# A change to a kernel

A Trainium2 kernel in Tile. Each change is traced through the code before it is run; then its result is given, and at the end why.

## The inputs

From the reference program:

~~~python
D_MODEL = 1024
BATCH = 1
SEQ = 512
DEPTH = 2
N_SUB = 3
HALF_STEP = 0.5
D_FF = 2816
CONV_WIDTH = 4
EPS = 1e-6
LRU_WIDTH = D_MODEL
LRU_HEADS = 8
LRU_BLOCK = LRU_WIDTH // LRU_HEADS
LRU_C = 8.0
SSD_WIDTH = D_MODEL
SSD_HEADDIM = 64
SSD_HEADS = SSD_WIDTH // SSD_HEADDIM
SSD_GROUPS = 2
SSD_STATE = 128
SSD_CHUNK = 128
SSD_CONV_DIM = SSD_WIDTH + 2 * SSD_GROUPS * SSD_STATE
HYB_SPLITS = (LRU_WIDTH, 2 * LRU_WIDTH, 2 * LRU_WIDTH + SSD_WIDTH, 2 * LRU_WIDTH + SSD_WIDTH + SSD_CONV_DIM)
HYB_IN = HYB_SPLITS[-1] + SSD_HEADS
HYB_OUT = LRU_WIDTH + SSD_WIDTH
MLSTM_WIDTH = 2 * D_MODEL
MLSTM_HEADS = 4
MLSTM_HEADDIM = MLSTM_WIDTH // MLSTM_HEADS
MLSTM_QKV_BLOCK = 4
MLSTM_CHUNK = 64
N_EVEN = (DEPTH + 1) // 2
N_ODD = DEPTH // 2
DEPTH_2 = 1
HEAD_DIM = 64
ATTN_GROUPS = ((128, 1), (512, 4), (2048, 16))
ATTN_HEADS_PER_GROUP = 4
ATTN_HEADS = ATTN_HEADS_PER_GROUP * len(ATTN_GROUPS)
ATTN_WIDTH = ATTN_HEADS * HEAD_DIM
ATTN_BLOCK = 128
ROPE_THETA = 500000.0
def setup_inputs(seed=0):
    out = dict(first_inputs(seed))
    for name, value in second_inputs(seed + 1).items():
        if name != "x":
            out[name + "_2"] = value
    return out
def setup_inputs(seed=0):
    import zlib
    import numpy as np
    out = dict(_drawn_inputs(seed))
    spreads = {}
    factors = {'lru_ba': 8.0,
     'lru_bx': 8.0,
     'ssd_conv_b': 2.992,
     'ssd_d': 3.202,
     'mlstm_conv_b': 3.139,
     'mlstm_norm_g': 2.741,
     'mlstm_skip': 4.074,
     'norm_mix_post_2': 3.839,
     'norm_ffn_pre_2': 3.513,
     'norm_ffn_post_2': 4.148,
     'iclr_a0_2': 5.989,
     'gn_w_2': 4.386,
     'gn_b_2': 8.0}
    for name, (base, spread) in spreads.items():
        noise = np.random.default_rng([zlib.crc32(name.encode()), seed]).standard_normal(out[name].shape)
        drawn = base * np.exp(spread * noise) if base else spread * noise
        out[name] = __import__('jax').numpy.asarray(drawn.astype(out[name].dtype))
    for name, factor in factors.items():
        out[name] = (out[name] * factor).astype(out[name].dtype)
    return out
~~~

## The kernel

This version passes the check below. Parts that the changes do not touch are left out, as marked.

~~~python
import math
from collections import deque
from contextlib import ExitStack, contextmanager
import numpy as np
import concourse.bacc as bacc
import concourse.bass as bass
import concourse.tile as tile
from concourse import mybir
from concourse.bass_utils import run_bass_kernel_spmd
F32 = mybir.dt.float32
F32R = mybir.dt.float32r
I32 = mybir.dt.int32
AF = mybir.ActivationFunctionType
OP = mybir.AluOpType
PSUM = bass.MemoryType.PSUM
T = 512
NEG = -1e30
def blocks(w, c=128):
    k, n = w.shape
    return np.ascontiguousarray(w.reshape(k // 128, 128, n // c, c).transpose(2, 1, 0, 3))
def cols(v):
    v = np.asarray(v)
    return v.reshape(-1, 128).T
def adat(w):
    return np.ascontiguousarray(w.T).reshape(-1, 8, 128, 1024)
def rows(v, n=128):
    o = np.zeros((n, 1), np.float32)
    o[:len(v), 0] = v
    return o
VEC = [
# ... lines 31 to 36 left out
VOFF = {}
# ... lines 38 to 41 left out
NVEC = _n
def layout(I):
    I = {k: np.asarray(v) for k, v in I.items()}
    A = {}
    A["x"] = np.ascontiguousarray(I["x"][0].T.reshape(8, 128, T).transpose(1, 0, 2))
    A["c"] = I["c"]
    V = dict(norm_g=cols(I["norm_g"]), ada_b0=cols(I["ada_b"][0]), ada_b1=cols(I["ada_b"][1]),
# ... lines 49 to 62 left out
    inv[:, :16] = np.tile((500000.0 ** (-np.arange(8) * 2.0 / 16)).astype(np.float32), 2)
# ... lines 64 to 96 left out
ALL = slice(0, T)
HALF = (slice(0, T // 2), slice(T // 2, T))
FEW, SOME, MANY = (3, 3, 2), (3, 4, 3), (3, 5, 5)
BANKS = dict(mm=2, ax=3)
class Slots:
    def __init__(s, net, st, name, n, space=None, side=None):
        s.name, s.n, s.space, s.side = name, n, space, side
        s.base = net.pool(st, name, 1, space, side)
        s.top = ExitStack()
        st.enter_context(s.top)
        s.rest, s.turn = {}, {}
    def more(s, net, n):
        s.top.close()
        s.rest = n
        s.pool = net.pool(s.top, s.name + "x", 1, s.space, s.side) if any(n.values()) else None
    def tile(s, tag, shape, dt):
        n, m = s.n.get(tag, 0), s.rest.get(tag, 0)
        k = s.turn.get(tag, 0) % (n + m)
        s.turn[tag] = k + 1
        if k < n:
            return s.base.tile(shape, dt, tag=tag, name=tag, bufs=n)
        return s.pool.tile(shape, dt, tag=tag + "x", name=tag, bufs=m)
class Norm:
    def __init__(s, net, pool, x, gain=None, then=None):
        s.net, s.x, s.gain, s.then = net, x, gain, then
        s.ms = [None, None]
        net.norms += 1
        s.acc = [net.t(tag=f"acc{net.norms}{i}", pool=pool, bufs=1) for i in range(1 if gain is None else 2)]
        s.n = [0, 0]
    def add(s, f, sl):
        net, nc = s.net, s.net.nc
        n = s.n[1 if sl is HALF[1] else 0] + 1
        sq = s.acc[0] if n == 1 else net.t(tag="sq")
        nc.scalar.activation(sq[:, sl], s.x[f][:, sl], AF.Square)
        if n < 8:
            if n > 1:
                nc.vector.tensor_add(s.acc[0][:, sl], s.acc[0][:, sl], sq[:, sl])
            if s.gain is not None:
                g, o = s.gain[:, f:f + 1], s.acc[1][:, sl]
                if n == 1:
                    nc.vector.tensor_scalar(o, sq[:, sl], g, None, OP.mult)
                else:
                    nc.vector.scalar_tensor_tensor(o, sq[:, sl], g, o, OP.mult, OP.add)
        for h in range(2):
            if sl is ALL or sl is HALF[h]:
                s.n[h] = n
                if n == 8:
                    s.ms[h] = net.aux()
                    w = [s.net.ones[:, :1]] + ([] if s.gain is None else [s.gain[:, f:f + 1]])
                    k = 0
                    for i, g in enumerate(w):
                        for j in range(2):
                            t = (2 * h + j) * 128
                            o = s.ms[h][:, 2 * i + j:2 * i + j + 1]
                            nc.tensor.matmul(o, s.acc[i][:, t:t + 128], s.net.ones[:, :1], start=(k == 0), stop=False,
                                             skip_group_check=True)
                            nc.tensor.matmul(o, sq[:, t:t + 128], g, start=False, stop=True, skip_group_check=True)
                            k += 1
    def finish(s, sl):
        if s.then:
            s.net.catch_up()
            s.then(s, sl)
    def scale(s, sl, eps=1e-6):
        net, vt = s.net, s.net.nc.vector
        h = HALF.index(sl)
        m = net.sm.tile([128, 2], F32, name=f"nm{h}")
        vt.tensor_scalar(m, s.ms[h][:, 0:2], 1.0 / 1024, eps, OP.mult, OP.add)
        r = net.rsqrt(m, 2)
        if s.gain is None:
            return net.spread(r, 2)
        m2 = net.col(2, f"nn{h}")
        vt.tensor_mul(m2, s.ms[h][:, 2:4], r)
        vt.tensor_mul(m2, m2, r)
        vt.tensor_scalar(m2, m2, 1.0 / 1024, eps, OP.mult, OP.add)
        r2 = net.rsqrt(m2, 2)
        vt.tensor_mul(m2, r2, r)
        one = net.col(2, f"nr{h}")
        vt.tensor_copy(one, r)
        return net.spread(m2, 2), one
class Net:
    def __init__(s, tc, st, A):
        s.tc, s.nc, s.A = tc, tc.nc, A
        nc = s.nc
        s.jobs = deque()
        s.norms = 0
        s.lane = ""
        s.const = s.pool(st, "const", 1)
        s.xp = s.pool(st, "xp", 1)
        s.hx = s.pool(st, "hx", 16)
        s.tmp = s.pool(st, "tmp", 3)
        s.sm = s.pool(st, "sm", 2)
        s.mods = s.pool(st, "mods", 1)
        s.ps, s.nbank = Slots(s, st, "ps", BANKS, PSUM), None
        s.banks()
        s.wp, s.room = Slots(s, st, "w", dict(zip(("raw", "whi", "wlo"), FEW)), side="right"), None
        s.weights(*MANY)
        s.vec = s.const.tile([128, NVEC], F32, name="vec")
        nc.sync.dma_start(s.vec, A["vec"])
        s.ones = s.const.tile([128, 128], F32, name="ones")
        nc.vector.memset(s.ones, 1.0)
        s.idn = s.const.tile([128, 128], F32, name="idn")
        nc.gpsimd.affine_select(s.idn, s.ones, pattern=[[-1, 128]], base=0, channel_multiplier=1,
                                compare_op=OP.is_equal, fill=0.0)
        s.idr = s.const.tile([128, 128], F32R, name="idr")
        nc.scalar.copy(s.idr, s.idn)
        m = s.t()[:, :128]
        nc.vector.memset(m, 0.0)
        nc.gpsimd.affine_select(m, m, pattern=[[1, 128]], base=0, channel_multiplier=-1, compare_op=OP.is_ge, fill=NEG)
        s.maskr = s.const.tile([128, 128], F32R, name="maskr")
        nc.scalar.copy(s.maskr, m)
    def pool(s, st, name, bufs, space=None, side=None):
        more = {} if space is None else dict(space=space)
        return st.enter_context(s.tc.tile_pool(name=name, bufs=bufs, side=side, reuse_waits="tile", **more))
    def v(s, name, k=0, n=None):
        o, c = VOFF[name]
        return s.vec[:, o + k:o + k + (n or 1)]
    def t(s, dt=F32, tag="tmp", pool=None, bufs=None):
        return (pool or s.tmp).tile([128, T], dt, tag=tag, name=tag, bufs=bufs)
    def col(s, n, name, p=128):
        return s.sm.tile([p, n], F32, name=name + s.lane)
    def banks(s, **n):
        n = n or dict(mm=4, ax=4)
        if s.nbank != n:
            s.nbank = n
            s.ps.more(s, {k: c - BANKS.get(k, 0) for k, c in n.items()})
    def psum(s, tag, n=T):
        return s.ps.tile(tag, [128, n], F32)
    def mm(s):
        return s.psum("mm")
    def aux(s):
        return s.psum("ch" if s.lane else "ax")
    def link(s, n=T):
        return s.psum("ch", n)
    @contextmanager
    def apart(s):
        s.lane = "c"
        yield
        s.lane = ""
    def split(s, src, pool, tag, bufs=None):
        hi, lo = s.t(F32R, tag, pool, bufs), s.t(F32R, tag, pool, bufs)
        s.nc.scalar.copy(hi, src)
        s.nc.vector.tensor_sub(lo, src, hi.bitcast(F32))
        return hi, lo
    def weights(s, raw, hi, lo):
        if s.room != (raw, hi, lo):
            s.room = raw, hi, lo
            s.wp.more(s, {k: n - m for k, n, m in zip(("raw", "whi", "wlo"), s.room, FEW)})
    def weight(s, src, small=False):
        if s.jobs and not small:
            s.jobs.popleft()()
        kc, c = src.shape[1:]
        n = kc * c
        if small:
            tile = lambda tag, dt: s.wp.base.tile([128, 128], dt, tag=tag + "s", name=tag + "s", bufs=2)
        else:
            tile = lambda tag, dt: s.wp.tile(tag, [128, 1024], dt)
        raw = tile("raw", F32)
        view = lambda t: t[:, :n].rearrange("p (k c) -> p k c", k=kc)
        s.nc.sync.dma_start(view(raw), src)
        hi, lo = tile("whi", F32R), tile("wlo", F32R)
        s.nc.scalar.copy(hi[:, :n], raw[:, :n])
        s.nc.gpsimd.tensor_sub(lo[:, :n], raw[:, :n], hi[:, :n].bitcast(F32))
        return view(hi), view(lo)
    def mm3(s, out, w, x, start, stop):
        t = s.nc.tensor
        t.matmul(out, w[0], x[0], start=start, stop=False)
        t.matmul(out, w[0], x[1], start=False, stop=False)
        t.matmul(out, w[1], x[0], start=False, stop=stop)
    def acc(s, p, w, X, sl=ALL):
        n = len(X)
        for k in range(n):
            s.mm3(p, [a[:, k] for a in w], [a[:, sl] for a in X[k]], k == 0, k == n - 1)
    def proj(s, src, X, c=128, halves=False):
        w = s.weight(src)
        p = s.mm()
        if not halves:
            s.acc(p[:c], w, X)
            return p
        n = len(X)
        for h, sl in enumerate(HALF):
            for k in range(n):
                for i, (a, b) in enumerate(((0, 0), (0, 1), (1, 0))):
                    s.nc.tensor.matmul(p[:c, sl], w[a][:, k], X[k][b][:, sl], start=(h == k == i == 0),
                                       stop=(h == 1 and k == n - 1 and i == 2), skip_group_check=True)
        return p
    def sweep(s, src, X, out, norm=None, split=4):
        m = 8 - split if norm else 8
        for f in range(m):
            out(f, s.proj(src(f), X), ALL)
            if norm:
                norm.add(f, ALL)
        if m < 8:
            w = [s.weight(src(f)) for f in range(m, 8)]
            for sl in HALF:
                for f in range(m, 8):
                    p = s.mm()[:, sl]
                    s.acc(p, w[f - m], X, sl)
                    out(f, p, sl)
                    norm.add(f, sl)
                norm.finish(sl)
    @contextmanager
    def modulation(s, *cs):
        with ExitStack() as st:
            s.ad = s.pool(st, "ad", 2)
            s.cb = []
            for i, c in enumerate(cs):
                cb = s.ad.tile([128, 1024], F32, name=f"cb{i}", bufs=1)
                s.nc.scalar.dma_start(cb, c.to_broadcast([128, 1024]))
                s.nc.scalar.activation(cb, cb, AF.Silu)
                s.cb.append(cb)
            yield
            s.catch_up()
    def catch_up(s):
        while s.jobs:
            s.jobs.popleft()()
    def ada_col(s, o, w, g, i, c=0):
        t = s.ad.tile([128, 1024], F32, name="adaw")
        s.nc.sync.dma_start(t, w[g, i])
        s.nc.vector.scalar_tensor_tensor(t, t, 1.0, s.cb[c], OP.mult, OP.mult, accum_out=o[:, i:i + 1])
    def ada(s, w, g, bias, name, last=None, c=0):
        o = s.mods.tile([128, 8], F32, name=name)
        def col(i):
            s.ada_col(o, w, g, i, c)
            if i == 7:
                s.nc.vector.tensor_add(o, o, bias)
                if last:
                    last(o)
        s.jobs += [lambda i=i: col(i) for i in range(8)]
        return o
    def mod_gate(s, l, sub):
        f = lambda gt: s.nc.vector.tensor_scalar(gt, gt, 1.0, 1.0 if sub == 1 else 0.5, OP.add, OP.mult)
        return s.ada(s.A[f"ada{l}"], 3 * sub + 2, s.v(f"ada_b{l}", 24 * sub + 16, 8), f"gt{l}{sub}", f)
    def mod_first(s, l, sub):
        b, n = f"ada_b{l}", f"{l}{sub}"
        w = s.A[f"ada{l}"]
        gain = lambda sc: s.nc.vector.scalar_tensor_tensor(sc, sc, 1.0, s.v("norm_g", 24 * l + 8 * sub, 8), OP.add, OP.mult)
        return (s.ada(w, 3 * sub, s.v(b, 24 * sub, 8), "sh" + n),
                s.ada(w, 3 * sub + 1, s.v(b, 24 * sub + 8, 8), "sc" + n, gain), s.mod_gate(l, sub))
    def mod_second(s, c):
        v = s.nc.vector
        w, out = s.A["ada2"], []
        for n, (pre, post) in enumerate((("mix_pre", "mix_post"), ("ffn_pre", "ffn_post"))):
            b = lambda i: s.v("ada_b2", 8 * (3 * n + i), 8)
            gain = lambda sc, pre=pre: v.scalar_tensor_tensor(sc, sc, 1.0, s.v(pre, 0, 8), OP.add, OP.mult)
            gate = lambda gt, post=post: v.tensor_mul(gt, gt, s.v(post, 0, 8))
            out.append((s.ada(w, 3 * n, b(0), f"sh2{n}", c=c), s.ada(w, 3 * n + 1, b(1), f"sc2{n}", gain, c),
                        s.ada(w, 3 * n + 2, b(2), f"gt2{n}", gate, c)))
        return out
    def first(s, norm, x, l, sub):
        b, w = f"ada_b{l}", s.A[f"ada{l}"]
        sh, sc = s.mods.tile([128, 8], F32, name="shf"), s.mods.tile([128, 8], F32, name="scf")
        rb = [norm.scale(sl) for sl in HALF]
        H = []
# ... lines 350 to 360 left out
    def fg2(s):
        t = s.mods.tile([128, 8], F32, name="fg2")
        s.nc.vector.tensor_mul(t, s.v("final_norm_g", 0, 8), s.v("final_norm_g", 0, 8))
        return t
    def rsqrt(s, x, n, copy=False):
        v = s.nc.vector
        if copy:
# ... lines 368 to 376 left out
        for _ in range(3):
# ... lines 378 to 381 left out
    def spread(s, r, n=4):
        rb = s.aux()[:, :128 * n]
        for j in range(n):
            s.nc.tensor.matmul(rb[:, j * 128:j * 128 + 128], r[:, j:j + 1].to_broadcast([128, 128]), s.idn,
                               start=(j == 0), stop=(j == n - 1), skip_group_check=True)
        return rb
    def square_sum(s, x):
        ms = s.aux()
        acc = None
# ... lines 391 to 401 left out
    def rms(s, x, eps=1e-6):
        ms = s.square_sum(x)
        m = s.col(4, "rms_m")
        s.nc.vector.tensor_scalar(m, ms, 1.0 / (128 * len(x)), eps, OP.mult, OP.add)
        return s.spread(s.rsqrt(m, 4))
    def modulator(s, x, g, sh, fg=None):
        H, late = [], []
        def half(norm, sl):
            if not H:
                H.extend((s.t(F32R, "hx", s.hx), s.t(F32R, "hx", s.hx)) for _ in range(8))
            rb = norm.scale(sl)
            if fg is not None:
                rb, r = rb
            for k in range(8):
                s.modulate_one(H[k], x[k], g[:, k:k + 1], sh[:, k:k + 1], rb, sl)
            if fg is not None:
                late.append((sl, r))
            if len(late) == 2:
                for sl, r in late:
                    rb = s.spread(r, 2)
# ... lines 422 to 425 left out
    def modulate_one(s, H, x, g, sh, rb, sl):
        nc = s.nc
        h, hi, lo = s.t()[:, sl], H[0][:, sl], H[1][:, sl]
        nc.vector.scalar_tensor_tensor(h, x[:, sl], g, rb, OP.mult, OP.mult)
        nc.scalar.activation(hi, h, AF.Identity, bias=sh)
        nc.vector.scalar_tensor_tensor(lo, h, sh, hi.bitcast(F32), OP.add, OP.subtract)
    def add_to(s, x, f, p, gt, sl=None):
        o = x[f] if sl is None else x[f][:, sl]
        s.nc.vector.scalar_tensor_tensor(o, p, gt[:, f:f + 1], o, OP.mult, OP.add)
    def ffn(s, x, H, wg, wu, wd, gt, norm):
        nc = s.nc
        with ExitStack() as st:
            hp = s.pool(st, "hid", 20)
            for c0 in range(0, 22, 8):
                c1 = min(c0 + 8, 22)
                hid = []
                for b in range(c0, c1):
                    pg, pu = [s.proj(w[b], H, halves=(b < 2)) for w in (wg, wu)]
                    g = s.t()
                    nc.scalar.activation(g, pg, AF.Silu)
                    nc.vector.tensor_mul(g, g, pu)
                    hid.append(s.split(g, hp, "hid"))
                n = norm(hp) if c1 == 22 else None
                s.sweep(lambda f: wd[f, :, c0:c1, :], hid, lambda f, p, sl: s.add_to(x, f, p, gt, sl), n)
        return n
    def conv(s, p, w, b, nchunk, k, bufs=3):
        nc = s.nc
        raw, acc = s.t(tag="cr", pool=s.ct, bufs=bufs), s.t(tag="ca", pool=s.ct)
        tap = lambda j: s.v(w, j * nchunk + k)
        nc.scalar.copy(raw, p)
        nc.scalar.activation(acc, p, AF.Identity, bias=s.v(b, k), scale=tap(3))
        for j in (1, 2, 3):
            nc.vector.scalar_tensor_tensor(acc[:, j:], raw[:, :T - j], tap(3 - j), acc[:, j:], OP.mult, OP.add)
        return acc, raw
    def softplus(s, out, x, t, u):
        nc = s.nc
        nc.scalar.activation(t, x, AF.Abs)
        nc.scalar.activation(t, t, AF.Exp, scale=-1.0)
        nc.vector.tensor_scalar(u, t, 1.0, None, OP.add)
        nc.vector.scalar_tensor_tensor(t, u, 1.0, t, OP.subtract, OP.subtract)
        nc.scalar.activation(u, u, AF.Ln)
        nc.vector.tensor_sub(u, u, t)
        nc.vector.scalar_tensor_tensor(out, x, 0.0, u, OP.max, OP.add)
    def hybrid(s, x, H, gt, norm):
        nc, A = s.nc, s.A
        vt, act, pe = nc.vector, nc.scalar, nc.tensor
        win = A["hin"]
        s.banks(mm=3, ax=3, ch=2)
        with ExitStack() as st:
            pers = s.pool(st, "pers", 12)
            s.ct = s.pool(st, "ct", 3)
            with ExitStack() as ss:
                keep = s.pool(ss, "keep", 1)
                pp = s.pool(ss, "pp", 2)
                y = s.ssd(H, pers, keep, pp)
            for k in range(8):
                z = s.t()
                act.activation(z, s.proj(win[16 + k], H), AF.Silu)
                vt.tensor_mul(y[k], y[k], z)
            s.banks()
            with ExitStack() as ss:
                yp = s.pool(ss, "yp", 16)
                lt = s.pool(ss, "lt", 3)
                Y = s.lru(H, yp, lt)
                for g in range(2):
                    rb = s.rms(y[4 * g:4 * g + 4])
                    for k in range(4 * g, 4 * g + 4):
                        vt.scalar_tensor_tensor(y[k], y[k], s.v("ssd_norm_g", k), rb, OP.mult, OP.mult)
                        Y.append(s.split(y[k], s.hx, "hx"))
                def out(f, w, sl):
                    p = s.mm()[:, sl]
                    for k in range(16):
                        s.mm3(p, [a[:, k % 8] for a in w[k // 8]], [a[:, sl] for a in Y[k]], k == 0, k == 15)
                    s.add_to(x, f, p, gt, sl)
                    n.add(f, sl)
                n = norm(lt)
                load = lambda f: [s.weight(A["hout"][f, :, 8 * i:8 * i + 8]) for i in (0, 1)]
                for f in range(7):
                    out(f, load(f), ALL)
                w = load(7)
                for sl in HALF:
                    out(7, w, sl)
                    n.finish(sl)
        return n
    def ssd(s, H, pers, keep, pp):
        nc, A = s.nc, s.A
        vt, act, pe = nc.vector, nc.scalar, nc.tensor
        win = A["hin"]
        conv = lambda k: s.conv(s.proj(win[24 + k], H, halves=k in (8, 9)), "ssd_conv_w", "ssd_conv_b", 12, k)[0]
        dt = s.proj(A["hdt"][0], H, 16, halves=True)
        bc = []
        for k in range(8, 12):
            c = conv(k)
            act.activation(c, c, AF.Silu)
            bc.append(s.split(c, pers, "pers"))
        dx, d1, d2, ds = [s.t(tag=g, pool=s.ct)[:16] for g in ("cr", "cr", "ca", "ca")]
        act.activation(dx, dt[:16], AF.Identity, bias=s.v("ssd_dt_bias")[:16])
        s.softplus(ds, dx, d1, d2)
        al = keep.tile([16, 1], F32, name="al")
        act.activation(al, s.v("ssd_a_log")[:16], AF.Exp)
        vt.tensor_scalar(dx, ds, al, -1.0, OP.mult, OP.mult)
        off = [0, 512, 896, 1152]
        cumh = keep.tile([16, 1280], F32R, name="cumh")
        cuml = keep.tile([16, 1280], F32R, name="cuml")
        tok = keep.tile([128, 2, 4, 16], F32, name="tok")
        pt = s.aux()
        one = d1
        vt.memset(one, 1.0)
        for i in range(4):
            n = T - 128 * i
            cum = s.t()[:16, :n]
            vt.tensor_tensor_scan(cum, one[:, :n], dx[:, 128 * i:], 0.0, OP.mult, OP.add)
            act.copy(cumh[:, off[i]:off[i] + n], cum)
            vt.tensor_sub(cuml[:, off[i]:off[i] + n], cum, cumh[:, off[i]:off[i] + n].bitcast(F32))
            pe.transpose(pt[:, i * 16:i * 16 + 16], ds[:, i * 128:i * 128 + 128], s.idn[:16, :16])
            pe.transpose(pt[:, 64 + i * 16:64 + i * 16 + 16], cum[:, :128], s.idn[:16, :16])
        flat = lambda a: a.rearrange("p a b -> p (a b)")
# ... lines 543 to 545 left out
        for g in range(2):
            c = keep.tile([128, 1280], F32, name=f"cb{g}")
            B, C = bc[g], bc[2 + g]
            for i in range(4):
                p = s.aux()
                n = T - 128 * i
                s.mm3(p[:, :n], [a[:, 128 * i:128 * i + 128] for a in B], [a[:, 128 * i:] for a in C], True, True)
                act.copy(c[:, off[i]:off[i] + n], p[:, :n])
            cb.append(c)
        xs = []
        xt = [keep.tile([128, 1024], F32, name=f"xt{i}") for i in range(4)]
# ... lines 557 to 568 left out
        for k in range(8):
            P = []
            for h in (2 * k, 2 * k + 1):
                e = pp.tile([128, 1280], F32, name="pmat")
# ... lines 573 to 590 left out
    def lru(s, H, yp, lt):
        nc, A = s.nc, s.A
        vt, act = nc.vector, nc.scalar
        win = A["hin"]
        c8, c8n, u, w = [s.sm.tile([128, 8], F32, name=n) for n in ("c8", "c8n", "c8u", "c8w")]
# ... lines 596 to 599 left out
        Y = []
        for k in range(8):
# ... lines 602 to 607 left out
            X = s.split(xc, lt, "lx", 2)
# ... lines 609 to 629 left out
    def mlstm(s, x, H, gt, norm):
        nc, A = s.nc, s.A
# ... lines 632 to 634 left out
        with ExitStack() as st:
# ... lines 636 to 638 left out
            zd, xd = dr.tile([16, 128, T], F32, name="zd"), dr.tile([8, 128, T], F32, name="xm")
            for k in range(8):
                nc.sync.dma_start(xd[k], x[k])
            bm = gp.tile([128, 32], F32, name="bm")
# ... lines 643 to 645 left out
            mq = gp.tile([128, 6, 16, 4], F32, name="mq")
            nc.sync.dma_start(mq, A["mqkv"])
            wgt = gp.tile([128, 48, 8], F32, name="wgt")
            nc.sync.dma_start(wgt, A["mgates"])
            def blockdiag(n, h):
                t = s.t()
                vt.tensor_mul(t.rearrange("p (c b o) -> p c b o", c=4, b=32),
                              mq[:, n, 4 * h:4 * h + 4].unsqueeze(2).to_broadcast([128, 4, 32, 4]),
                              bm.unsqueeze(1).unsqueeze(3).to_broadcast([128, 4, 32, 4]))
                return t
            eff = gp.tile([128, 2, 16, 8], F32, name="eff")
            pg = s.aux()
            for h in range(4):
                bd = [blockdiag(3 + n, h) for n in range(3)]
                for c in range(4):
                    k = 4 * h + c
                    w = [b[:, c * 128:c * 128 + 128] for b in bd]
                    pe.matmul(pg[:, k * 8:k * 8 + 8], w[0], wgt[:, k], start=True, stop=False, skip_group_check=True)
                    pe.matmul(pg[:, k * 8:k * 8 + 8], w[1], wgt[:, 16 + k], start=False, stop=True, skip_group_check=True)
                    pe.matmul(pg[:, 128 + k * 8:136 + k * 8], w[2], wgt[:, 32 + k], start=True, stop=True,
                              skip_group_check=True)
            vt.tensor_copy(eff.rearrange("p a b c -> p (a b c)"), pg[:, :256])
            xc, vh = [], []
            pgate = s.aux()
            with ExitStack() as ss:
                s.ct = s.pool(ss, "ct", 3)
                for k in range(16):
                    c, raw = s.conv(s.proj(up[k], H, halves=k < 4), "mlstm_conv_w", "mlstm_conv_b", 16, k, 5)
                    f = s.t(tag="ml", pool=ml)
                    act.activation(f, c, AF.Silu)
                    xc.append(f)
                    g = 32 * (k % 4)
                    pe.matmul(pgate[g:g + 8], eff[:, 0, k], f, start=(k < 4), stop=False, skip_group_check=True)
                    pe.matmul(pgate[g:g + 8], eff[:, 1, k], raw, start=False, stop=(k >= 12), skip_group_check=True)
                    if k % 4 == 0:
                        raws = []
                    raws.append(raw)
                    if k % 4 == 3:
                        bd = blockdiag(2, k // 4)
                        for i in range(4):
# ... lines 686 to 690 left out
                            a = s.col(1, "vsum")
                            act.activation(v, p, AF.Identity, accum_out=a)
                            vt.tensor_scalar(a, a, 1.0 / 512, None, OP.mult)
                            vt.tensor_scalar(v, v, a, None, OP.subtract)
                            vh.append(v)
            mp = s.pool(st, "mp", 1)
            g5 = ExitStack()
# ... lines 698 to 700 left out
            for j in range(4):
                act.copy(gs[32 * j:32 * j + 8], pgate[32 * j:32 * j + 8])
            pi, pf = s.aux(), s.aux()
            sel = gp.tile([128, 2, 4], F32, name="gsel")
# ... lines 705 to 710 left out
            G = lambda n: gq.tile([4, T], F32, name=n)
            ig, nf, sp, u, w = G("ig"), G("nf"), G("sp"), G("gu"), G("gw")
            nb = s.sm.tile([4, 1], F32, name="nb")
# ... lines 714 to 723 left out
            mh, mlo = mp.tile([4, T], F32R, name="mh"), mp.tile([4, T], F32R, name="mlo")
# ... lines 725 to 731 left out
            tok = gp.tile([128, 2, 4, 4], F32, name="mtok")
# ... lines 733 to 736 left out
            def scores(h):
# ... lines 738 to 754 left out
                P = hp.tile([128, 1280], F32, name="pk", bufs=2)
                P = [P[:, o:o + T - 128 * i] for i, o in enumerate(off)]
                selh = s.idr[:4, h:h + 1].to_broadcast([4, 128])
                for i in range(4):
                    n = T - 128 * i
                    S = s.aux()[:, :n]
# ... lines 761 to 801 left out
            def gate(a, b):
                for k in range(a, b):
                    z = s.t(tag="zg", pool=hp, bufs=2)
                    act.activation(z, s.proj(up[16 + k], H), AF.Silu)
                    act.dma_start(zd[k], z)
            Y = []
            P = scores(0)
            for h in range(4):
# ... lines 810 to 813 left out
                P = P1
# ... lines 815 to 822 left out
    def shift(s, p, mu, o):
        nc = s.nc
        t = s.t()
        nc.scalar.activation(t, p, AF.Identity, scale=s.v("shift_mu", mu))
        om = s.omu[:, mu:mu + 1]
        nc.vector.scalar_tensor_tensor(o[:, 1:], p[:, 1:], om, t[:, :T - 1], OP.mult, OP.add)
        nc.vector.tensor_scalar(o[:, :1], p[:, :1], om, None, OP.mult)
        return o
    def head_sums(s, sq):
        p = s.aux()
        for j in range(4):
            s.nc.tensor.matmul(p[:, 2 * j:2 * j + 2], sq[:, j * 128:j * 128 + 128], s.blk2, start=(j == 0), stop=(j == 3),
                               skip_group_check=True)
        return p[:, :8]
    def spread2(s, r):
        rb = s.aux()
        for j in range(4):
            for h in range(2):
                s.nc.tensor.matmul(rb[64 * h:64 * h + 64, j * 128:j * 128 + 128],
                                   r[:, 2 * j + h:2 * j + h + 1].to_broadcast([128, 64]), s.idn, start=(j == 0),
                                   stop=(j == 3), skip_group_check=True)
        return rb
    def wkv_inputs(s, c, H, LA, W, wk, bvd):
        nc, A = s.nc, s.A
        vt, act, pe = nc.vector, nc.scalar, nc.tensor
        win = A["win2"]
        K = math.exp(-0.5)
# ... lines 850 to 860 left out
        act.activation(a, pa, AF.Sigmoid, bias=s.v("iclr_a0", c))
        act.activation(G, pw, AF.Sigmoid, bias=s.v("decay_w0", c))
        vt.tensor_tensor_scan(G, s.reset, G, 0.0, OP.mult, OP.add)
        AR, BT, GA = W["AR"][:, n], W["BT"][:, n], [g[:, n] for g in W["GA"]]
# ... lines 865 to 872 left out
        act.activation(kn, k, AF.Identity, scale=s.v("k_k", c))
# ... lines 874 to 877 left out
        BK = wk.tile([128, 8, 128], F32, tag="BK", name="BK", bufs=1)
# ... lines 879 to 881 left out
        act.activation(a, a, AF.Identity, scale=s.v("k_a", c), bias=s.oka[:, c:c + 1])
# ... lines 883 to 912 left out
    def wkv_inverse(s, W, wk, dr):
        nc = s.nc
        vt, pe = nc.vector, nc.tensor
        Q = (nc.sync.dma_start, nc.scalar.dma_start)
        dma = Q[0]
        nd = dr.tile([64, 32, 32], F32, name="nd")
        td = dr.tile([64, 2, 32, 32], F32, name="td")
# ... lines 920 to 924 left out
        X = wk.tile([64, 32, 32], F32, tag="XT", name="Xt", bufs=1)
        dma(X, nd)
        nc.gpsimd.affine_select(X, X, pattern=[[1, 32], [-1, 32]], base=0, channel_multiplier=0, compare_op=OP.not_equal,
                                fill=1.0)
        tmp = wk.tile([64, 256], F32, name="Xu", bufs=1)
# ... lines 930 to 934 left out
        Xn = wk.tile([64, 32, 32], F32, tag="XN", name="Xn", bufs=1)
# ... lines 936 to 939 left out
        T1 = wk.tile([128, 2, 8, 32], F32, tag="T1", name="T1", bufs=1)
        Z = wk.tile([128, 2, 8, 32], F32, tag="Z", name="Z", bufs=1)
# ... lines 942 to 947 left out
        for p in range(2):
            G = [g[:, p] for g in W["GA"]]
# ... lines 950 to 956 left out
            for h in range(2):
                lo, hi = half(h)
                TT = G[1 - h]
# ... lines 960 to 963 left out
    def wkv_chain(s, W, wk):
# ... lines 965 to 967 left out
        AR, BT, GA, V, E = (W[k] for k in ("AR", "BT", "GA", "V", "E"))
        two = lambda a: a.rearrange("p (n t) -> p n t", n=2)
        S = None
        for i in range(8):
            UV = wk.tile([128, 2, 2, 64], F32, tag="UV", name="UV", bufs=2)
# ... lines 973 to 980 left out
            R = wk.tile([128, 2, 64], F32, tag="R", name="R", bufs=2)
# ... lines 982 to 988 left out
            if i < 7:
# ... lines 990 to 992 left out
                S1 = wk.tile([128, 2, 64], F32, tag="S", name="S", bufs=2)
# ... lines 994 to 1005 left out
            if i < 7:
                S = S1
    def wkv_out(s, c, W, wk, od):
        nc = s.nc
        vt, act = nc.vector, nc.scalar
        y = W["V"][:, c % 2].rearrange("p n t -> p (n t)")
        sq = s.t(tag="sqc", pool=wk, bufs=1)
        act.activation(sq, y, AF.Square)
        m = s.col(8, "gvar")
        vt.tensor_scalar(m, s.head_sums(sq), 1.0 / 64, 64e-5, OP.mult, OP.add)
        act.activation(y, y, AF.Identity, scale=s.v("gn_w", c))
        vt.tensor_mul(y, y, s.spread2(s.rsqrt(m, 8)))
        act.activation(y, y, AF.Identity, bias=s.v("gn_b", c))
        nc.sync.dma_start(od[c], y)
    def rope_tables(s, pool):
# ... lines 1021 to 1023 left out
        C, S = s.t(tag="rcs", pool=pool, bufs=2), s.t(tag="rcs", pool=pool, bufs=2)
# ... lines 1025 to 1041 left out
    def queries(s, H, at):
        vt, act, pe = s.nc.vector, s.nc.scalar, s.nc.tensor
        win = s.A["win2"]
        C, S = s.rope_tables(at)
        rm = at.tile([128, 128], F32, name="rm", bufs=1)
# ... lines 1047 to 1063 left out
    def attention(s, H, at, aq, qk):
        nc, A = s.nc, s.A
# ... lines 1066 to 1068 left out
        for n in range(2):
            m = s.t()[:, :128]
            vt.memset(m, 0.0)
            if n:
                v = m.rearrange("p (a b) -> p a b", b=4)
                b4 = at.tile([128, 4], F32, name="b4", bufs=1)
# ... lines 1075 to 1078 left out
            r = at.tile([128, 128], F32R, name=f"mk{n}", bufs=1)
# ... lines 1080 to 1082 left out
        for g in range(3):
            t = at.tile([128, 4, 256], F32, name="vtok", tag="vtok", bufs=3)
# ... lines 1085 to 1092 left out
        s.banks(mm=2, ax=3, ch=2, po=1)
        num, mst, lst = {}, [], []
        for g in range(3):
            ms = at.tile([128, 4, 4], F32, name="mst", tag="mst", bufs=3)
            ls = at.tile([128, 4, 4], F32, name="lst", tag="lst", bufs=3)
            mst.append(ms)
            lst.append(ls)
            for pair in range(2):
                po = s.psum("po")
                for j in (2 * pair, 2 * pair + 1):
# ... lines 1103 to 1123 left out
                    X = mybir.AxisListType.X
# ... lines 1125 to 1159 left out
        M, L = [], []
# ... lines 1161 to 1182 left out
        for pair in range(2):
            heads = at.tile([4, 128], F32, name=f"heads{pair}")
# ... lines 1185 to 1195 left out
    def mix(s, x, H, post, norm):
        nc, A = s.nc, s.A
# ... lines 1198 to 1200 left out
        s.banks(mm=3, ax=3, ch=2)
        with ExitStack() as st:
            op = s.pool(st, "op", 1)
            dr = s.pool(st, "dr2", 2, bass.MemoryType.DRAM)
            gd = dr.tile([16, 128, T], F32, name="gd", bufs=1)
            s.omu = op.tile([128, 26], F32, name="omu")
            vt.tensor_scalar(s.omu, s.v("shift_mu", 0, 26), -1.0, 1.0, OP.mult, OP.add)
            s.oka = op.tile([128, 8], F32, name="oka")
            vt.tensor_scalar(s.oka, s.v("k_a", 0, 8), -1.0, 1.0, OP.mult, OP.add)
            s.blk2 = op.tile([128, 2], F32, name="blk2")
            s.blk = op.tile([128, 128], F32, name="blk")
# ... lines 1212 to 1215 left out
            s.gmask = op.tile([128, 128], F32, name="gmask")
# ... lines 1217 to 1222 left out
            xd, bvd, od = [dr.tile([8, 128, T], F32, name=n, bufs=1) for n in ("xd", "bvd", "od")]
            for k in range(8):
                nc.sync.dma_start(xd[k], x[k])
            with ExitStack() as ss:
# ... lines 1227 to 1232 left out
                LA = s.split(la, wk, "LA", 2)
                def gates(a, b):
                    for k in range(a, b):
                        g = s.t()
                        act.activation(g, s.proj(win[44 + k], H), AF.Sigmoid)
                        act.dma_start(gd[k], g)
# ... lines 1239 to 1241 left out
                for b in range(4):
# ... lines 1243 to 1245 left out
                    W = {k: (wo if b % 2 else we).tile([128, 2] + f, F32, name=k) for k, f in
# ... lines 1247 to 1260 left out
            SG = s.split(sg, op2, "SG", 2)
            O, MR = [], []
# ... lines 1263 to 1271 left out
            with ExitStack() as ss:
                at = s.pool(ss, "at", 1)
                oa = s.attention(H, at, aq, qk)
                OR = [s.split(o, s.hx, "hx") for o in O]
# ... lines 1276 to 1281 left out
                OA = [s.split(o, op2, "oa", 4) for o in oa]
# ... lines 1283 to 1285 left out
            with ExitStack() as ss:
                mp = s.pool(ss, "mp2", 16)
                M = []
                for f in range(8):
# ... lines 1290 to 1293 left out
                    nc.gpsimd.tensor_add(g, g, MR[f])
                    M.append(s.split(g, mp, "M"))
                for k in range(8):
                    x[k] = s.t(tag="x", pool=s.xp, bufs=8)
                    nc.sync.dma_start(x[k], xd[k])
                ys = [s.t(tag="ys", pool=mp, bufs=8) for _ in range(8)]
                n = Norm(s, mp, ys, then=s.poster(x, ys, post, mp, norm))
                s.sweep(lambda f: A["wo2"][f], M, lambda f, p, sl: act.copy(ys[f][:, sl], p), n)
    def poster(s, x, ys, gg, pool, norm=None, out=None):
        m = norm(pool) if norm else None
        def half(n, sl):
            rb = n.scale(sl)
            for k in range(8):
                y = ys[k][:, sl]
                s.nc.vector.scalar_tensor_tensor(y, y, gg[:, k:k + 1], rb, OP.mult, OP.mult)
                s.nc.gpsimd.tensor_add(x[k][:, sl], x[k][:, sl], y)
                if m:
                    m.add(k, sl)
                else:
                    s.nc.sync.dma_start(out[:, k, sl], x[k][:, sl])
            if m:
                m.finish(sl)
        return half
    def relu_ffn(s, x, H, post, dst):
        nc, A = s.nc, s.A
        s.weights(*MANY)
        with ExitStack() as st:
            hp = s.pool(st, "hid2", 20)
            ys = [s.t(tag="ys", pool=hp, bufs=8) for _ in range(8)]
            def out(f, p, sl):
                if q == 0:
                    nc.scalar.copy(ys[f][:, sl], p)
                else:
                    nc.vector.tensor_add(ys[f][:, sl], ys[f][:, sl], p)
            for q in range(4):
                hid = []
                for b in range(8 * q, 8 * q + 8):
                    g = s.t()
                    nc.scalar.activation(g, s.proj(A["wf1"][b], H, halves=b < 4), AF.Relu)
                    nc.vector.tensor_mul(g, g, g)
                    hid.append(s.split(g, hp, "hid"))
                n = Norm(s, hp, ys, then=s.poster(x, ys, post, hp, out=dst)) if q == 3 else None
                s.sweep(lambda f: A["wf2"][f, :, 8 * q:8 * q + 8], hid, out, n)
def build(tc, A, out, phases="00 01 02 10 11 12 mix ffn".split()):
    nc = tc.nc
    with ExitStack() as st:
# ... lines 1340 to 1350 left out
        def follow(g, sh, fg=None, gain=None):
            then, H = s.modulator(x, g, sh, fg)
            return lambda pool: Norm(s, pool, x, gain, then), H
        mod = ExitStack()
        if order:
            mod.enter_context(s.modulation(A["c"]))
            H = s.first(n, x, *order[0])
            mods[order[0]] = None, None, s.mod_gate(*order[0])
        for i, (l, sub) in enumerate(order):
            sh, g, gt = mods[l, sub]
            last = i == len(order) - 1
            if sub == 1:
                mod.close()
# ... lines 1364 to 1375 left out
            elif second:
# ... lines 1377 to 1380 left out
                g = s.mods.tile([128, 8], F32, name="gfg")
# ... lines 1382 to 1393 left out
            H = H1
# ... lines 1395 to 1400 left out
        if "mix" in phases:
            after, H1 = follow(*m2[1::-1])
            s.mix(x, H, m1[2], after)
            H = H1
# ... lines 1405 to 1409 left out
def kernel(**inputs):
    nc = bacc.Bacc("TRN2", target_bir_lowering=False, num_devices=1)
    arrays = layout(inputs)
    A = {n: nc.dram_tensor(n, a.shape, mybir.dt.from_np(a.dtype), kind="ExternalInput").ap() for n, a in arrays.items()}
    out = nc.dram_tensor("out", (128, 8, T), F32, kind="ExternalOutput").ap()
    with tile.TileContext(nc) as tc:
        build(tc, A, out)
    r = run_bass_kernel_spmd(nc, [arrays], core_ids=[0])
    o = np.asarray(r.results[0]["out"])
    return np.ascontiguousarray(o.transpose(1, 0, 2).reshape(1024, T).T).reshape(1, T, 1024)
~~~

## The check

Each version is built for the chip and then run in the instruction-level simulator with its race detector on. The run must end, and the outputs must be finite and agree with the reference within bounds. A version can fail by a data race, a semaphore race, a deadlock, NaN or inf, wrong values, a read of memory that it has not written, or a refusal by the build. The simulator fills memory that was never written with NaN and refuses most reads of bytes that still belong to an earlier tile. Tile gives a tile its slot at its first write; tiles of one tag take their slots in the order in which the code first writes them, while other ready work may be reordered; a deadlock over slots is found when the kernel is built.

## Change 1, to the kernel above

~~~diff
--- before.py
+++ after.py
@@ -153,7 +153,7 @@
                             nc.tensor.matmul(o, sq[:, t:t + 128], g, start=False, stop=True, skip_group_check=True)
                             k += 1
     def finish(s, sl):
-        if s.then:
+        if s.then and s.n[HALF.index(sl)] == 8:
             s.net.catch_up()
             s.then(s, sl)
     def scale(s, sl, eps=1e-6):
@@ -179,6 +179,7 @@
         nc = s.nc
         s.jobs = deque()
         s.norms = 0
+        s.ahead, s.ahead2 = 3, 6
         s.lane = ""
         s.const = s.pool(st, "const", 1)
         s.xp = s.pool(st, "xp", 1)
@@ -233,10 +234,12 @@
         yield
         s.lane = ""
     def split(s, src, pool, tag, bufs=None):
-        hi, lo = s.t(F32R, tag, pool, bufs), s.t(F32R, tag, pool, bufs)
-        s.nc.scalar.copy(hi, src)
-        s.nc.vector.tensor_sub(lo, src, hi.bitcast(F32))
-        return hi, lo
+        o = s.t(F32R, tag, pool, bufs), s.t(F32R, tag, pool, bufs)
+        s.split_to(o, src)
+        return o
+    def split_to(s, o, src):
+        s.nc.scalar.copy(o[0], src)
+        s.nc.vector.tensor_sub(o[1], src, o[0].bitcast(F32))
     def weights(s, raw, hi, lo):
         if s.room != (raw, hi, lo):
             s.room = raw, hi, lo
@@ -279,20 +282,30 @@
                     s.nc.tensor.matmul(p[:c, sl], w[a][:, k], X[k][b][:, sl], start=(h == k == i == 0),
                                        stop=(h == 1 and k == n - 1 and i == 2), skip_group_check=True)
         return p
-    def sweep(s, src, X, out, norm=None, split=4):
+    def passes(s, src, keep=4):
+        n = len(src)
+        held = []
+        for i in range(n):
+            w = s.weight(src[i])
+            if i >= n - keep:
+                held.append(w)
+            yield i, w, HALF[0]
+        for i, w in enumerate(held, n - len(held)):
+            yield i, w, HALF[1]
+        for i in range(n - len(held)):
+            yield i, s.weight(src[i]), HALF[1]
+    def sweep(s, src, X, out, norm=None, split=4, keep=4):
         m = 8 - split if norm else 8
         for f in range(m):
             out(f, s.proj(src(f), X), ALL)
             if norm:
                 norm.add(f, ALL)
         if m < 8:
-            w = [s.weight(src(f)) for f in range(m, 8)]
-            for sl in HALF:
-                for f in range(m, 8):
-                    p = s.mm()[:, sl]
-                    s.acc(p, w[f - m], X, sl)
-                    out(f, p, sl)
-                    norm.add(f, sl)
+            for i, w, sl in s.passes([src(f) for f in range(m, 8)], keep):
+                p = s.mm()[:, sl]
+                s.acc(p, w, X, sl)
+                out(m + i, p, sl)
+                norm.add(m + i, sl)
                 norm.finish(sl)
     @contextmanager
     def modulation(s, *cs):
@@ -439,8 +452,21 @@
             for c0 in range(0, 22, 8):
                 c1 = min(c0 + 8, 22)
                 hid = []
-                for b in range(c0, c1):
-                    pg, pu = [s.proj(w[b], H, halves=(b < 2)) for w in (wg, wu)]
+                first = 0 if c0 else s.ahead
+                if first:
+                    hid = [(s.t(F32R, "hid", hp), s.t(F32R, "hid", hp)) for _ in range(first)]
+                    for i, w, sl in s.passes([w[b] for b in range(first) for w in (wg, wu)]):
+                        p = s.mm()[:, sl]
+                        s.acc(p, w, H, sl)
+                        if i % 2 == 0:
+                            pg = p
+                            continue
+                        g = s.t()[:, sl]
+                        nc.scalar.activation(g, pg, AF.Silu)
+                        nc.vector.tensor_mul(g, g, p)
+                        s.split_to([a[:, sl] for a in hid[i // 2]], g)
+                for b in range(c0 + first, c1):
+                    pg, pu = [s.proj(w[b], H) for w in (wg, wu)]
                     g = s.t()
                     nc.scalar.activation(g, pg, AF.Silu)
                     nc.vector.tensor_mul(g, g, pu)
@@ -1327,9 +1353,19 @@
                     nc.vector.tensor_add(ys[f][:, sl], ys[f][:, sl], p)
             for q in range(4):
                 hid = []
-                for b in range(8 * q, 8 * q + 8):
+                first = 0 if q else s.ahead2
+                if first:
+                    hid = [(s.t(F32R, "hid", hp), s.t(F32R, "hid", hp)) for _ in range(first)]
+                    for i, w, sl in s.passes([A["wf1"][b] for b in range(first)]):
+                        p = s.mm()[:, sl]
+                        s.acc(p, w, H, sl)
+                        g = s.t()[:, sl]
+                        nc.scalar.activation(g, p, AF.Relu)
+                        nc.vector.tensor_mul(g, g, g)
+                        s.split_to([a[:, sl] for a in hid[i]], g)
+                for b in range(8 * q + first, 8 * q + 8):
                     g = s.t()
-                    nc.scalar.activation(g, s.proj(A["wf1"][b], H, halves=b < 4), AF.Relu)
+                    nc.scalar.activation(g, s.proj(A["wf1"][b], H), AF.Relu)
                     nc.vector.tensor_mul(g, g, g)
                     hid.append(s.split(g, hp, "hid"))
                 n = Norm(s, hp, ys, then=s.poster(x, ys, post, hp, out=dst)) if q == 3 else None
~~~

### Trace

1. Hunks, in order.
- `finish`: the guard `s.n[HALF.index(sl)] == 8` is added; touches the counter `s.n` and the timing of `s.then`.
- `__init__`: constants `ahead = 3`, `ahead2 = 6`.
- `split`: body moved to `split_to`; same two instructions.
- `passes` (new) and `sweep`: weights loaded one by one, tags `raw`, `whi`, `wlo`; PSUM tag `mm`; `finish` called after every `add`.
- `ffn`: first 3 blocks computed by halves from 6 weights; tags `hid` (pool of 20), `tmp`, `mm`; `halves=` dropped.
- `relu_ffn`: first 6 blocks by halves; tags `hid` (pool `hid2`, 20), `tmp`, `mm`; `halves=` dropped.

2. `finish` callers. All printed calls pass a member of `HALF`, so `HALF.index(sl)` resolves. In `sweep`: four `add(f, ALL)` give `s.n = [4, 4]`; half 0 adds give 5, 6, 7, 8, and `then` fires on the fourth only. Half 1 runs 5..8 likewise. In `hybrid`: seven ALL adds, then one per half gives 8, and the guard is true. In `poster`: eight `m.add(k, sl)` per half gives 8. Any `finish` call in `mlstm` or `build` is left out and is not traced.

3. `sweep` through `passes`, n = 4, keep = 4. `i >= 0` holds all four weights. Yields: (0..3, half 0), then `enumerate(held, 0)` gives (0..3, half 1); `range(0)` is empty. Block index `m + i` is 4..7 in the old order. `Norm.add` at n == 8 uses `sq` and `gain[:, f]` with f = 7 in both halves, as the accumulation needs. Live weights: four, against five `whi`/`wlo` slots under MANY. One shift: `s.weight` pops `s.jobs` between matmul groups. The jobs write `mods` columns, and `finish` still runs `catch_up()` before `then`.

4. `passes` with n = 6, keep = 4. Loads w0..w5 with half 0; held are i >= 2. Second loop: `enumerate(held, 2)` yields 2, 3, 4, 5. Third loop: `range(2)` reloads src[0], src[1] as tiles w6, w7 for half 1. Every (i, half) pair appears once: 12 yields.

5. Do the weight slots suffice? `Slots.tile` takes `k = turn % (n + m)`. MANY = (3, 5, 5) over FEW = (3, 3, 2): `whi` has 3 base + 2 extra, `wlo` 2 base + 3 extra. If turns match across tags, the sequence reuses a place five loads later. w5 needs w0's place; w0's last reader is its half-0 matmul group, which waits on nothing later. w6 needs w1's place, also free after half 0. w7 needs w2's, released after (2, half 1), which is written before the load of w7. 

6. The sub-tags rotate separately, so the worst phase is counted. `whi` base (3 slots): in a window of four consecutive held tiles at most 3 fall in base and 2 in extra. `wlo`: at most 2 in base, 3 in extra. Each fits. While w5 is written, the live set is w2..w5, four consecutive, and w7 is written only after all held readers appear in program order. No cycle forms with five slots.

7. Which room is in force? `relu_ffn` calls `s.weights(*MANY)` itself. For `ffn`, `__init__` sets MANY, and any further setting lines are in `build`, left out. With SOME (`wlo` 3) four held tiles might deadlock. The passing `ffn` ends in `s.sweep(..., n)` with `w = [s.weight(src(f)) for f in range(m, 8)]`, four tiles all read again in half 1, with no `weights` call inside `ffn`. That build had no deadlock, so at least four slots of each tag likely exist throughout `ffn`. With exactly four, w4 takes w0's place, w5 w1's, w6 w2's after (2, half 1): still acyclic.

8. Pairing in `ffn`. The list `[w[b] for b in range(first) for w in (wg, wu)]` is wg0, wu0, wg1, wu1, wg2, wu2; even i is gate, odd is up. The comprehension's `w` is local to it. Sequence in half 1: 2, 3, 4, 5, 0, 1, so pairs (2,3), (4,5), (0,1) stay adjacent and `pg` always belongs to the same block and half as `p`. `hid[i // 2]` gives 1, 2, 0. `pg` and `g` carry the same slice, shape [128, 256].

9. PSUM. `s.mm()[:, sl]` is a new one-bank tile per yield; `acc` opens with `start=True` at k = 0. The Trainium skill, "PSUM — Partial Sum Buffer", states that such a first matmul clears the written bits of the whole bank on the quadrants it writes; only one group lives in each tile, so nothing else is cleared. Two tiles, `pg` and `p`, are live at once; `mm` has at least 2 banks. `pg` is read by ScalarE, `p` by VectorE, in separate tiles. `tensor_mul(g, g, p)` has one PSUM input, the limit that page sets. Only columns `sl` are written and read.

10. `hid` first writes. In `ffn` six tiles are first written in half 0, order hi0, lo0, hi1, lo1, hi2, lo2; half 1 completes them before the remaining five blocks. Total for c0 = 0: 6 + 10 = 16 of 20 slots. `hid` has 8 entries, matching `wd[f, :, 0:8, :]`. The loop `range(c0 + first, c1)` is 3..7, then 8..15 and 16..21 with `first = 0`. In `relu_ffn`: 12 tiles, then b = 6, 7, total 16; q = 3 runs 24..31. The full-width readers in `sweep` come after both halves are written, so no unwritten column is read.

11. `tmp` (3 slots): each `g` is written on `sl` by the activation, read by `tensor_mul` and `split_to` on the same `sl`, and released. One is live at a time in program order. `o[0].bitcast(F32)` now acts on a slice; `modulate_one` has `hi = H[0][:, sl]` and `hi.bitcast(F32)`, a legal 4-byte view at offset 1024 bytes. `copy` into F32R on ScalarE and `tensor_sub` on VectorE are SBUF operands starting at partition 0.

12. Reads of `H`. Both halves of `H` are written by `modulator.half` inside the previous phase's `finish`, earlier in program order, and Tile orders the reads. The dropped `halves=` form leaves the remaining blocks at matmul width 512, one bank. No pool, tag or buffer count grows, so space is unchanged. The two extra loads per call pop two more jobs earlier, and a pop is guarded by `if s.jobs`; those jobs use pool `ad`, with their own two slots.

13. Weighing. No fault follows from the printed lines. The riskiest new access is the reload of w6, w7 while four weights are held; it closes on `for i, w in enumerate(held, n - len(held))` standing before the reloads, and on the slot counts of steps 5 to 7. The residual risk is any unseen `finish` call in `mlstm` under the new guard. The forecast is a pass.

Verdict before the run: it passes the check (chance of passing: 90 in 100).

### Result

The version deadlocked.

~~~text
DeadlockException: Deadlock detected!
Tile whis_19293 (needed by I-19295, InstTensorCopy from kernel.py::260) is waiting for a slot of tag 'whis' (without tag= or offset=, a tile's tag is its name) of pool 'w' (bufs=2); all of that tag's slots are held by whis_18278, whis_18518.
Tile raws_20442 (needed by I-20443, InstDMACopy from kernel.py::258) is waiting for a slot of tag 'raws' (without tag= or offset=, a tile's tag is its name) of pool 'w' (bufs=2); all of that tag's slots are held by raws_19291, raws_19531.
Tile mm_3417 (needed by I-3418, InstMatmult from kernel.py::265) is waiting for a slot of tag 'mmx' of pool 'psx' (bufs=1); all of that tag's slots are held by mm_3228.
Tile wlo_3641 (needed by I-3643, InstTensorTensor from kernel.py::261) is waiting for a slot of tag 'wlox' of pool 'wx' (bufs=1); all of that tag's slots are held by wlo_3414.
Tile mm_3693 (needed by I-3694, InstMatmult from kernel.py::265) is waiting for a slot of tag 'mm' (without tag= or offset=, a tile's tag is its name) of pool 'ps' (bufs=2); all of that tag's slots are held by mm_3460, mm_3595.
Tile whi_3787 (needed by I-3789, InstTensorCopy from kernel.py::260) is waiting for a slot of tag 'whi' (without tag= or offset=, a tile's tag is its name) of pool 'w' (bufs=3); all of that tag's slots are held by whi_3413, whi_3689, whi_3738.
Tile raw_3883 (needed by I-3884, InstDMACopy from kernel.py::258) is waiting for a slot of tag 'raw' (without tag= or offset=, a tile's tag is its name) of pool 'w' (bufs=3); all of that tag's slots are held by raw_3638, raw_3785, raw_3834.
Tile whi_3836 (needed by I-3838, InstTensorCopy from kernel.py::260) is waiting for a slot of tag 'whix' of pool 'wx' (bufs=1); all of that tag's slots are held by whi_3640.
If the tiles on a line above must be live at the same time, raise bufs= for their tag or give some of them another tag.
  line 1451, in kernel: with tile.TileContext(nc) as tc:
~~~

## Trying a fix

The decisive line is `mm_3417`, which waits for the one `mmx` slot held by `mm_3228`. Counting instructions back through `ssd`, `mm_3228` is `dt` and `mm_3417` is the projection of `conv(10)`. `dt` is read only by the write of `dx`, after four convolutions. `dx` has tag `cr`, so its first write follows that of `conv(10)`'s `raw`, which needs `mm_3417`: a cycle. `Slots.turn` stores `k + 1`. With four `mm` places, likely in force in the one earlier `ffn`, its 72 tiles left turn 4, so `dt` took 4 % 3 = 1, a base place. The half passes, `s.ahead` = 3, make 78 tiles: turn 2, the single `mmx` place. The other lines are likely consequences. Draining `dt` before the convolutions frees its bank, whatever its place; retuning `s.ahead` would only move the rotation.

~~~diff
--- before.py
+++ after.py
@@ -540,4 +540,6 @@
         conv = lambda k: s.conv(s.proj(win[24 + k], H, halves=k in (8, 9)), "ssd_conv_w", "ssd_conv_b", 12, k)[0]
         dt = s.proj(A["hdt"][0], H, 16, halves=True)
+        dx = s.t(tag="cr", pool=s.ct)[:16]
+        act.activation(dx, dt[:16], AF.Identity, bias=s.v("ssd_dt_bias")[:16])
         bc = []
         for k in range(8, 12):
@@ -545,6 +547,5 @@
             act.activation(c, c, AF.Silu)
             bc.append(s.split(c, pers, "pers"))
-        dx, d1, d2, ds = [s.t(tag=g, pool=s.ct)[:16] for g in ("cr", "cr", "ca", "ca")]
-        act.activation(dx, dt[:16], AF.Identity, bias=s.v("ssd_dt_bias")[:16])
+        d1, d2, ds = [s.t(tag=g, pool=s.ct)[:16] for g in ("cr", "ca", "ca")]
         s.softplus(ds, dx, d1, d2)
         al = keep.tile([16, 1], F32, name="al")
~~~

`dx` now drains `dt` before any convolution asks for a bank, so `conv(10)` can take `mmx` at every rotation. `dx` keeps one of three `cr` slots through four convolutions; each `raw` dies inside its own `conv`, so two slots suffice, and `d1` fits later. Space is unchanged. The remaining risk is a second fault behind this one: the `mm` and weight rotations may also shift in `mlstm` and `mix`, whose left-out lines cannot be checked. A pass is likelier. Chance of passing: 82 in 100.

The patched version passed the check.

The run confirms that draining `dt` before the convolutions breaks the cycle, and that the shifted rotations in `mlstm` and `mix`, left-out lines included, build and pass; the patched version was not run on a chip. The patch cures the fault and keeps the whole change. Its cost is one of the three `cr` slots, which `dx` holds through the four convolutions. `pgate`, an `s.aux()` tile held over 16 projections, is another place to check; lines that may draw `s.aux()` in that loop are left out.

## Why change 1 failed

The rule is in `Slots.tile`: a rotation assigns each tile to a sub-tag by its turn, whether or not a slot elsewhere is free. A tile whose last reader waits for a later tile of the same sub-tag is safe only if that sub-tag has another slot that comes free. Before the change `dt` happened to sit in such a sub-tag, because `turn` survives `more` and the earlier count suited it; nothing in `ssd` ensured that.

On a chip. The build stops while the instructions are being ordered, so no program exists and nothing reaches a chip.

The trace in hindsight. No step visited `ssd`. Step 5 quoted `k = turn % (n + m)` but applied it to weight tags only. Step 9 closed PSUM with "`mm` has at least 2 banks", a count local to the changed phases, and did not ask whether later phases see the same rotation as before.

The printed code showed what to ask: `passes` in `ffn` turns 6 `s.mm()` calls into 12, and the extra 6 is no multiple of 4, so the turn at the entry of `hybrid` moves if `ffn` runs with four `mm` places.

Step 12's "No pool, tag or buffer count grows" is true, but the shift moves tiles between tags without any growth. Step 13's "No fault follows from the printed lines" is false, and the risk it left open, an unseen `finish` call in `mlstm`, is not what the message reports; the patched version passed with the guard in place.

Step 7's possible deadlock under SOME is not run, and its "at least four slots of each tag" holds for `whi` and `wlo` only: `raw` has three under each of FEW, SOME and MANY. Step 12's claim that `modulator.half` writes `H` is false for the first `ffn`, whose `H` comes from `H = s.first(n, x, *order[0])`. Step 1's "`finish` called after every `add`" holds for the adds by halves only. None of these slips bears on the deadlock.

To carry over. When a change alters how many tiles a phase draws from an allocator whose turn counter persists across phases, recount the counter at the entry of each later phase. Check every long-lived tile there against the slot count of the sub-tag it now lands in, and against the write order of its reader's output tag.
